# A change to a kernel

A Trainium2 kernel in Tile. Each change is traced through the code before it is run; then its result is given, and at the end why.

## The inputs

From the reference program:

~~~python
D_MODEL = 1024
BATCH = 1
SEQ = 256
DEPTH = 1
HEAD_DIM = 64
N_HEADS_A = D_MODEL // (2 * HEAD_DIM)
N_HEADS_B = D_MODEL // (2 * HEAD_DIM)
WIDTH_A = N_HEADS_A * HEAD_DIM
WIDTH_B = N_HEADS_B * HEAD_DIM
MIX_WIDTH = WIDTH_A + WIDTH_B
N_IDX_HEADS = 8
IDX_DIM = 64
TOPK_MAX = 256
D_FF = 2816
N_BUCKETS = 32
MAX_DISTANCE = 128
SPARSE_BLOCK = 32
SB_BLOCK = 128
N_SUBLAYERS = 3
N_MOD = 3 * N_SUBLAYERS
EPS = 1e-6
IN_SIZES = [WIDTH_A, WIDTH_A, WIDTH_A, N_IDX_HEADS * IDX_DIM, IDX_DIM, N_IDX_HEADS,
            WIDTH_B, WIDTH_B, WIDTH_B]
IN_COLS = sum(IN_SIZES)
IN_SPLITS = list(np.cumsum(IN_SIZES)[:-1])
FOURIER_GROUPS = 4
FOURIER_WIDTH = D_MODEL // 2
FOURIER_GROUP_DIM = FOURIER_WIDTH // FOURIER_GROUPS
MLA_HEADS = 8
QK_NOPE_DIM = 64
QK_ROPE_DIM = 32
V_HEAD_DIM = (D_MODEL // 2) // MLA_HEADS
Q_LORA_RANK = 384
KV_LORA_RANK = 256
Q_BLOCK = 128
ROPE_THETA = 10000.0
NORM_EPS = 1e-6
N_ADA = 9
SPLIT_1 = FOURIER_WIDTH
SPLIT_2 = SPLIT_1 + Q_LORA_RANK
def setup_inputs(seed=0):
    out = dict(first_inputs(seed))
    for name, value in second_inputs(seed + 1).items():
        if name != "x":
            out[name + "_2"] = value
    return out
def setup_inputs(seed=0):
    import zlib
    import numpy as np
    out = dict(_drawn_inputs(seed))
    spreads = {}
    factors = {'g_out_a': 5.218,
     'g_out_b': 5.179,
     'ada_b_2': 4.914,
     'ffn1_norm_2': 8.0,
     'mix_norm_2': 8.0,
     'q_norm_2': 8.0,
     'w_q_up_2': 8.0,
     'kv_norm_2': 8.0,
     'w_kv_up_2': 3.713,
     'w_mla_out_2': 3.765,
     'ffn2_norm_2': 55.033,
     'final_norm_2': 8.753}
    for name, (base, spread) in spreads.items():
        noise = np.random.default_rng([zlib.crc32(name.encode()), seed]).standard_normal(out[name].shape)
        drawn = base * np.exp(spread * noise) if base else spread * noise
        out[name] = __import__('jax').numpy.asarray(drawn.astype(out[name].dtype))
    for name, factor in factors.items():
        out[name] = (out[name] * factor).astype(out[name].dtype)
    return out
~~~

## The kernel

This version passes the check below. Parts that the changes do not touch are left out, as marked.

~~~python
import math
from contextlib import ExitStack
import numpy as np
import concourse.bass as bass
import concourse.bass_isa as bass_isa
import concourse.tile as tile
from concourse import mybir
from concourse._compat import with_exitstack
F32 = mybir.dt.float32
F32R = mybir.dt.float32r
I32 = mybir.dt.int32
AF = mybir.ActivationFunctionType
OP = mybir.AluOpType
AX = mybir.AxisListType
D = 1024
S = 256
# ... lines 17 to 20 left out
LOW = -3.0e38
TAKEN = -3.3e38
# ... lines 23 to 43 stand in the diff
    def __init__(self, chunk, lo, n):
        self.chunk, self.lo, self.n = chunk, lo, n
        self.left = chunk.users
# ... lines 47 to 69 left out
        self.acc = None
        self.nxt = None
        self.ready = False
@with_exitstack
def body(ctx: ExitStack, tc: tile.TileContext, I, K, out, upto=99):
    nc = tc.nc
    PE, ACT, DVE, POOL = nc.tensor, nc.scalar, nc.vector, nc.gpsimd
# ... lines 77 to 80 left out
    const = ctx.enter_context(tc.tile_pool(name="const", bufs=1))
    rawp = ctx.enter_context(tc.tile_pool(name="rawp", bufs=RAWS))
    wp = ctx.enter_context(tc.tile_pool(name="wp", bufs=PIECES))
# ... lines 84 to 88 left out
    def bank(tag):
        cnt[0] += 1
        return ps.tile([128, 512], F32, tag=tag, name=f"{tag}_{cnt[0]}", bufs=4 if tag == "acc" else 2)
    ctx.enter_context(tc.manual_schedule())
    h = const.tile([128, 2, D], F32, name="h")
    nTh = const.tile([128, 2, 8, 128], F32R, name="nTh")
    nTl = const.tile([128, 2, 8, 128], F32R, name="nTl")
# ... lines 96 to 104 left out
    W = {}
# ... lines 106 to 111 left out
    def mat_chunks(key, ap, kt, c0, n, users, k00=0):
# ... lines 113 to 118 left out
        W[key] = [p for c in cs for p in c.pieces]
# ... lines 120 to 125 left out
        order = gcs[0] + gcs[1] + dcs[0] + dcs[1]
# ... lines 127 to 130 left out
        S0, A0 = vecs["S", 0], vecs["A", 0]
# ... lines 132 to 137 left out
        order = group(0)
# ... lines 139 to 198 left out
    items = [(c, i) for c in loads for i in range(c.steps)]
# ... lines 200 to 228 left out
    calm = [False]
    share = [0, 0]
    def vec_init(v):
        settle()
        v.acc = T(accp, [128, 1024], F32, "acc")
# ... lines 234 to 328 left out
    def tick(n=1, eng=None):
        st["debt"] = min(st["debt"] + n, n + DEBT[min(phase[0], 5)])
        while st["debt"] > 0 and not blocked():
            st["debt"] -= step(eng)
        if calm[0]:
            settle(1)
    phase = [0]
    def close():
        calm[0] = False
        for v in phase_vecs[phase[0]]:
            while not vecs[v].ready:
                assert not blocked(), "modulation waits for room"
                step()
        settle()
        phase[0] += 1
    def need(p, eng=None):
        while p.h is None:
            assert not blocked(), "weights wait for room"
# ... lines 347 to 351 left out
    def mm3(o, ah, al, bh, bl, first, last):
        PE.matmul(o, ah, bh, start=first, stop=False)
        PE.matmul(o, al, bh, start=False, stop=False)
        PE.matmul(o, ah, bl, start=False, stop=last)
    def run(gen, n):
        for _ in range(n):
# ... lines 358 to 370 stand in the diff
        POOL.tensor_scalar(v, ssum[:, 0:1], ssum[:, 1:2], add, op0=OP.add, op1=OP.add)
        POOL.tensor_tensor(r, v, mhalf, op=OP.pow)
        return r
    def squares(src, ssum, c, n=512):
# ... lines 375 to 384 left out
        G = mod["G"]
# ... lines 386 to 412 left out
        POOL.tensor_scalar(diag, ident, r, 1.0, op0=OP.mult, op1=OP.mult)
# ... lines 414 to 422 left out
    def affine(t, q, src):
# ... lines 424 to 431 left out
        hi, lo = nTh[:, t, 2 * q:2 * q + 2, :], nTl[:, t, 2 * q:2 * q + 2, :]
        n3 = n.rearrange("p (a b) -> p a b", b=128)
        DVE.tensor_copy(hi, n3)
        DVE.tensor_tensor(lo, n3, hi.bitcast(F32), op=OP.subtract)
    def split_T(hi, lo, pt, n):
        src = pt[:, :n].rearrange("p (a b) -> p a b", b=128)
        ACT.activation(hi, src, AF.Copy)
        DVE.tensor_tensor(lo, src, hi.bitcast(F32), op=OP.subtract)
    def ffn(key, post, late):
# ... lines 441 to 447 stand in the diff
                for j in range(j0, j1):
                    p = W[key, "gu", b][j]
# ... lines 450 to 454 left out
                if j1 == 4:
                    hh = T(fp, [128, 512], F32, "hh")[:, 0:256]
                    ACT.activation(hh, o[:, 0:256], AF.Silu)
# ... lines 458 to 465 stand in the diff
                cnt[0] += 1
                hT[b] = [fp.tile([128, 2, 256], F32R, tag=f"ht{i}", name=f"ht{i}_{cnt[0]}", bufs=HTS) for i in "hl"]
                return hT[b]
            def tr(t, b):
                hh = hs[t, b]
                pt = bank("tr")
                for i in range(2):
                    PE.transpose(pt[:, i * 128:(i + 1) * 128], hh[:, i * 128:(i + 1) * 128], ident)
                hi, lo = hT[b] if t else halves(b)
                ts = slice(t * 128, (t + 1) * 128)
                split_T(hi[:, :, ts], lo[:, :, ts], pt, 256)
# ... lines 477 to 508 left out
            def dn(t, b, tk=True, part=(0, 2), cols=(0, 2)):
# ... lines 510 to 521 left out
                if tk:
                    tick()
# ... lines 524 to 548 stand in the diff
            for b in range(AHEAD if late is None else 2, NB - 1):
                calm[0] = b < NB - 2
                if late is None and b == AHEAD + 3:
                    drain(an)
# ... lines 553 to 567 left out
            if key == "f3":
                gub(b, 0, 2), dn(0, b - 1), gub(b, 2, 4, False)
                dn(1, b - 2)
                dn(0, b, False)
# ... lines 572 to 593 stand in the diff
    rows_in = T(nrm, [40, 128], F32, "xq")
    ACT.dma_start(rows_in[0:8, :], I["c"].rearrange("o (k p) -> (o k) p", p=128))
# ... lines 596 to 601 left out
    POOL.affine_select(out=ident, in_=ident, compare_op=OP.not_equal, fill=1.0, base=0,
                       pattern=[[-1, 128]], channel_multiplier=1)
# ... lines 604 to 608 left out
    pt = bank("tr")
# ... lines 610 to 612 left out
    def opening(gub, dn):
        with tc.tile_pool(name="start", bufs=1) as sp:
# ... lines 615 to 682 left out
    def angles():
        with tc.tile_pool(name="angles", bufs=1) as sp:
# ... lines 685 to 724 left out
    acc = ffn("f0", True, None)
    if upto == 1:
        drain(update(1, acc, True))
# ... lines 728 to 746 stand in the diff
        for p in pieces:
            need(p)
            for kk in range(p.n):
                PE.matmul(o, p.h[:, kk, ws], xh(k), start=k == 0, stop=False)
                PE.matmul(o, p.l[:, kk, ws], xh(k), start=False, stop=False)
                PE.matmul(o, p.h[:, kk, ws], xl(k), start=False, stop=k == n - 1)
# ... lines 753 to 768 stand in the diff
        for k, p in enumerate(W[key]):
            need(p)
            for c in range(2):
# ... lines 772 to 779 stand in the diff
                tc.tile_pool(name="m2", bufs=4) as m2:
            big = lambda shape, dt=F32: T(m4, shape, dt, "m4")
            tmp = lambda n: T(m2, [128, 768], F32, "tmp")[:, :n]
            relb = T(m1, [32, 8], F32, "relb")
            nc.sync.dma_start(relb, I["rel_bias"])
            oneh = tmp(384)[:32]
# ... lines 786 to 791 left out
            def head(i):
                return 2 * (i % 4) + i // 4
            def place(i):
                return slice((i // 4) * 64, (i // 4) * 64 + 64), i % 4
# ... lines 796 to 808 left out
            causal = T(m1, [128, 256], F32, "causal")
            POOL.memset(causal, 0.0)
            POOL.affine_select(out=causal, in_=causal, compare_op=OP.is_ge, fill=LOW, base=128,
# ... lines 812 to 827 stand in the diff
                PE.transpose(o[:, :72], kw[:, t * 128:(t + 1) * 128], ident[:72, :72])
# ... lines 829 to 834 left out
                kin = tmp(128)
# ... lines 836 to 838 left out
                return kin
            def ki_T(t, kin):
# ... lines 841 to 887 stand in the diff
                for i in range(8):
                    m8 = T(m2, [128, 8], F32, "m8")
                    DVE.max(m8, sc[t])
                    DVE.match_replace(sc[t], in_to_replace=m8, in_values=sc[t], imm_value=TAKEN)
                    if i % 2:
                        yield
                DVE.tensor_scalar(sc[t], sc[t], -3.2e38, -BIG, op0=OP.is_gt, op1=OP.mult)
                DVE.tensor_tensor(keep[t], sc[t], causal[:, 256 - w:256], op=OP.add)
                yield
            bias = []
            def load_bias():
                q = len(bias)
# ... lines 900 to 920 stand in the diff
                PE.matmul(zB[:, 0:256].rearrange("p (e t) -> p e t", e=2), identr, after.unsqueeze(1).to_broadcast([128, 2, 128]), start=False, stop=True,
                          skip_group_check=True)
                L = tmp(768)
# ... lines 924 to 940 left out
            def sb_o(g, zB, aT):
                for e in range(2):
                    hs = slice(head(2 * g + e) * 64, head(2 * g + e) * 64 + 64)
                    o0 = zB[:, 256 + e * 64:256 + e * 64 + 64]
                    o1 = zB[:, 384 + e * 64:384 + e * 64 + 64]
                    PE.matmul(o0, aT[:, e * 256:e * 256 + 128], vb[:, 0, hs], start=True, stop=True)
# ... lines 947 to 955 stand in the diff
                r = T(nrm, [128, 1], F32, "rs")
                DVE.tensor_scalar(v, ssum[:, 0:1], 1.0 / 512, EPS, op0=OP.mult, op1=OP.add)
# ... lines 958 to 961 left out
                pt = bank("tr")
# ... lines 963 to 966 left out
            def logits(t, h0):
                nh = 4 - 2 * t
                w = 128 * (t + 1)
# ... lines 970 to 976 stand in the diff
                lg = tmp(512)
# ... lines 978 to 987 left out
            def weigh(t, h0, p, o, v):
# ... lines 989 to 995 left out
                for e in range(nh):
                    hs = slice(head(h0 + e) * 64, head(h0 + e) * 64 + 64)
# ... lines 998 to 1000 left out
                yield
            den = {t: T(m1, [128, 8], F32, f"den{t}") for t in range(2)}
# ... lines 1003 to 1025 stand in the diff
                exps(*seq[i], *lgs[i])
            def do_T(i):
                t, h0 = seq[i]
                if h0 == 0:
                    ops[t] = bank("acc")
                wgs[i] = weigh(t, h0, lgs.pop(i)[0], ops[t], va)
                run(wgs[i], 1)
            def do_V(i):
                drain(wgs.pop(i))
            def do_n(i):
                t = i // 2
                if i % 2 == 0:
                    if not oa:
                        oa.append(big([128, 2, 512]))
                    DVE.reciprocal(rec[t], den[t])
# ... lines 1041 to 1047 stand in the diff
            def products(t, part):
                if part == "wob":
                    accs[t] = [bank("acc"), bank("acc")]
# ... lines 1051 to 1076 stand in the diff
        leave()
        return
    late = between(acc, True)
    acc = ffn("f1", True, late)
    if upto == 3:
        drain(update(1, acc, True))
        leave()
        return
    late = between(acc, True)
    acc = ffn("f2", False, late)
    if upto == 4:
        drain(update(1, acc, False))
        leave()
        return
    late = between(acc, False)
    def mix2(late):
        with tc.tile_pool(name="x4", bufs=11) as x4, tc.tile_pool(name="x1", bufs=1) as x1p, \
                tc.tile_pool(name="x2", bufs=3) as x2:
# ... lines 1095 to 1107 left out
            def rope(dst, src, t, heads):
# ... lines 1109 to 1113 left out
                DVE.tensor_tensor(a[:, :, 16:32], x1, s, op=OP.mult)
                DVE.tensor_tensor(dst[:, :, 0:16], x1, c, op=OP.mult)
# ... lines 1116 to 1126 stand in the diff
                squares(o2[:, 0:128], ssum, 2, 128)
                ms = T(nrm, [128, 2], F32, "ms2")
# ... lines 1129 to 1136 left out
                DVE.scalar_tensor_tensor(l[:, 384:512], o[:, 384:512], r[:, 1:2], gl[:, 384:512], op0=OP.mult, op1=OP.mult)
# ... lines 1138 to 1147 stand in the diff
            def lat_T(t):
                l = lat[t]
                pt = bank("tr")
                for i in range(3):
                    PE.transpose(pt[:, i * 128:(i + 1) * 128], l[:, i * 128:(i + 1) * 128], ident)
                split_T(qlh[:, t], qll[:, t], pt, 384)
                pt = bank("tr")
# ... lines 1155 to 1161 stand in the diff
                    need(p)
                    for c in range(2):
# ... lines 1164 to 1173 stand in the diff
                    for c in range(2):
# ... lines 1175 to 1199 stand in the diff
                for s in range(2):
                    PE.matmul(o, U[:, s, g * 128:(g + 1) * 128], cs[:, s, :], start=s == 0, stop=s == 1)
                ab = tmp(512)
                ACT.activation(ab, o, AF.Copy)
                return ab
            fo = [None, None]
            def four2(g, ab):
                if g % 2 == 0:
                    fo[0] = bank("tr")
                o = fo[0][:, (g % 2) * 256:(g % 2) * 256 + 256]
                PE.matmul(o, cd[:, 0:128], ab[:, 0:256], start=True, stop=False)
                PE.matmul(o, cd[:, 128:256], ab[:, 256:512], start=False, stop=True)
                if g % 2:
# ... lines 1213 to 1228 stand in the diff
                        if ct % 2 == 0:
                            o = bank("gu")
                        column(W[f"g{nme}{c}"], ct, o[:, (ct % 2) * 256:(ct % 2) * 256 + 256],
                               lambda k: nTh[:, :, k, :], lambda k: nTl[:, :, k, :], ct == 3)
                        if ct == 0:
                            th[nme][c] = big([128, 4, 256])
# ... lines 1235 to 1259 stand in the diff
                        o = bank("acc")
                    column(W[key], ct, o[:, (ct % 2) * 256:(ct % 2) * 256 + 256], lambda k: xh[:, k, :],
                           lambda k: xl[:, k, :], ct == 7)
# ... lines 1263 to 1279 stand in the diff
                              kT[h0 // 4][:, h0 % 4 + e, :],
                              start=True, stop=True)
                nm = T(x2, [128, 2], F32, "nm")
                DVE.tensor_reduce(nm, o.rearrange("p (e s) -> p e s", s=256), op=OP.max, axis=AX.X, negate=True)
                p = tmp(512)
                for e in range(2):
                    ACT.activation(p[:, e * 256:(e + 1) * 256], o[:, e * 256:(e + 1) * 256], AF.Exp, bias=nm[:, e:e + 1],
                                   accum_out=den[t][:, h0 + e:h0 + e + 1])
                return p
            def weigh(t, h0, p, o):
                pt = bank("tr")
                for i in range(4):
                    PE.transpose(pt[:, i * 128:(i + 1) * 128], p[:, i * 128:(i + 1) * 128], ident)
                pT = tmp(512)
                ACT.activation(pT, pt, AF.Copy)
                yield
                for e in range(2):
# ... lines 1297 to 1355 stand in the diff
        drain(update(1, acc, False))
        leave()
        return
    late = between(acc, False)
# ... lines 1360 to 1363 left out
        POOL.tensor_scalar(mod["F"], mod["F"], 32.0, 1.0, op0=OP.mult, op1=OP.mult)
    def final(t):
        w = T(accp, [128, 1024], F32, "acc")
        DVE.scalar_tensor_tensor(w, h[:, t, :], rst[t], mod["F"], op0=OP.mult, op1=OP.mult)
# ... lines 1368 to 1372 left out
        F = mod["F"]
# ... lines 1374 to 1379 left out
            DVE.tensor_tensor(u, accs[min(i, 1)][:, c0 % 512:c0 % 512 + c1 - c0], mod["G"][:, cs], op=OP.mult)
# ... lines 1381 to 1389 left out
        POOL.tensor_tensor(r, v, mhalf, op=OP.pow)
# ... lines 1391 to 1405 left out
    th = 2 * np.pi * (np.outer(s, s) % 256) / 256
# ... lines 1407 to 1423 left out
    arrays, I, K = {}, {}, {}
# ... lines 1425 to 1432 left out
        I[n] = ap
    for n, a in tables().items():
        arrays[n] = np.ascontiguousarray(a)
        K[n] = nc.dram_tensor(n, a.shape, F32, kind="ExternalInput").ap()
# ... lines 1437 to 1441 left out
~~~

## The check

Each version is built for the chip and then run in the instruction-level simulator with its race detector on. The run must end, and the outputs must be finite and agree with the reference within bounds. A version can fail by a data race, a semaphore race, a deadlock, NaN or inf, wrong values, a read of memory that it has not written, or a refusal by the build. The simulator fills memory that was never written with NaN and refuses most reads of bytes that still belong to an earlier tile. Tile gives a tile its slot at its first write; tiles of one tag take their slots in the order in which the code first writes them, while other ready work may be reordered; a deadlock over slots is found when the kernel is built.

## Change 1, to the kernel above

~~~diff
--- before.py
+++ after.py
@@ -23,21 +23,14 @@
 PIECES = 10
 AHEAD = 3
 MORE = 3
-ORDER1 = "z c z t q q t c q q s t s o z d o k c z t s k t o x k c k s c o L g C L E T g L t L b E E T V t T t L E t b h t t V t T b t n b E L t T V n V t E h V T a t V a p n a p a t n u u u t p t p r t t r t t r u m t m r"
-S0 = 3
-S1 = 2
-START1 = 1
-LVA = (1, 0, 0, 1)
-LVB = (1, 0, 1, 9)
-Q1 = 1
-Q2 = 2
+END = {0: "AA.dd.AA.BBT.B.eeuBuuuxffgUgmhm..h", 2: "AA.dd.AA.BBT.B.eeuBuuuxffgUgmhm..h", 3: "AA.dd.AA.BBT.B.eeuBuuuxffgUgmhm..h"}
+START = {2: "lAA.AA,,lBBTl.lBBdldlCCU.CC.ee.DDV.DD.ff.", 3: "lAA.AA,,lBBTl.lBBdldlCCU.CC.ee.DDV.DD.ff.", 5: "llAA.lAAl,,BBT.BBdldlCCU.CC.ee.DDV.DD.ff."}
+MIX1 = "3.lAlA.AA..lBlB.BlB.l.PDD.DD..FF.FF..w.X2Q.iiQ.Q.jjQ.ReG.eG.eG.eG.eeyK.dK.dK.dK.dzc.q.z.q.sq.ocszo.k.q..ccczk.xdsk.k.s.oLogCLEgTLh.LEbE.b.V.TE.L.VTnb..TL.b..ETV.V.ET.nhV.Vana..a.a.unupp.pup.rur.mmr.r..."
+MIX2 = "..lAlAA.A.l.BB.NFlF.FlF.l.PDD.DD..EE.IXGG.GG..yvyvw.vw.vw.w.ppp.pp.rrr.rr.a.hha.a.hha.a.a.a.a.sfsTf.fsTf.VfsTf.VTVnfOsf.sTb.b.sTb.Vb.sTVb.Tb.VVnb.Ob.mm.mm.mm.mm.Cxx.xx.xx.xx.uuuuzz.zz.zMz.Mzz."
 RAWS = 6
 HTS = 3
 DEBT = [3, 1, 3, 2, 0, 2]
-LATE = {2: (1, 0, 0, 1, 1, 1, 1), 3: (1, 0, 0, 1, 1, 1, 1), 5: (2, 1, 1, 0, 0, 0, 1)}
-START2 = 2
 ROOM1 = (2, 24)
-FILL = ((1, 1, 1, 1, 1, 1, 0, 0, 0, 1), (1, 1, 1, 1, 1, 0, 1, 1, 0, 1))
 WIDE = {0: 3, 2: 0, 3: 0, 5: 0}
 EXTRA = {3: 4}
 class Piece:
@@ -358,13 +351,26 @@
             if next(gen, "end") == "end":
                 return False
         return True
-    def every(gen, *ns):
-        for n in ns:
-            run(gen, n)
-            yield
     def drain(gen):
         for _ in gen:
             pass
+    def play(order, gens, acts):
+        count = {}
+        for x in order:
+            i = count.get(x, 0)
+            count[x] = i + 1
+            if x in gens:
+                run(gens[x], 1)
+            elif x in acts:
+                acts[x](i)
+            elif x in ".,":
+                tick(1, POOL if x == "," else None)
+            else:
+                share[0] = int(x)
+        for x, g in gens.items():
+            assert not run(g, 1), "parts left of " + x
+    def lazy(f, *args):
+        yield from f(*args)
     def rstd_of(ssum, add):
         v = T(nrm, [128, 1], F32, "ms")
         r = T(nrm, [128, 1], F32, "rs")
@@ -441,7 +447,7 @@
         with tc.tile_pool(name=key, bufs=2) as fp, ExitStack() as fx:
             acc = {}
             gus, hs, hT = {}, {}, {}
-            def gu(t, b, j0, j1, tk=True):
+            def gu(t, b, j0, j1):
                 if j0 == 0:
                     gus[t, b] = bank("gu")
                 o = gus[t, b]
@@ -458,8 +464,6 @@
                     hs[t, b] = hh
                     if t == 0 or b < NB - 1:
                         times(t, b)
-                if tk:
-                    tick()
             def times(t, b):
                 DVE.tensor_tensor(hs[t, b], hs[t, b], gus[t, b][:, 256:512], op=OP.mult)
             def halves(b):
@@ -524,25 +528,12 @@
             if late is None:
                 opening(gub, dn)
             else:
-                L = LATE[phase[0]]
-                run(late, L[0])
-                gu(0, 0, 0, 2)
-                run(late, L[1])
-                gu(0, 0, 2, 4, False)
-                run(late, L[2])
-                tick(2, POOL)
-                run(late, L[3])
-                gu(0, 1, 0, 2, False), tr(0, 0)
-                run(late, L[4])
-                tick(1)
-                run(late, L[5])
-                gu(0, 1, 2, 4, False)
-                dn(0, 0, False, (0, 1))
-                run(late, L[6])
-                dn(0, 0, False, (1, 2))
-                drain(late)
-                gu(1, 0, 0, 2, False), tr(0, 1), tick(), gu(1, 0, 2, 4), dn(0, 1)
-                gu(1, 1, 0, 2, False), tr(1, 0), tick(), gu(1, 1, 2, 4), dn(1, 0)
+                acts = {"A": lambda i: gu(0, 0, i, i + 1), "B": lambda i: gu(0, 1, i, i + 1),
+                        "C": lambda i: gu(1, 0, i, i + 1), "D": lambda i: gu(1, 1, i, i + 1),
+                        "T": lambda i: tr(0, 0), "U": lambda i: tr(0, 1), "V": lambda i: tr(1, 0),
+                        "d": lambda i: dn(0, 0, False, (i, i + 1)), "e": lambda i: dn(0, 1, False, (i, i + 1)),
+                        "f": lambda i: dn(1, 0, False, (i, i + 1))}
+                play(START[phase[0]], {"l": late}, acts)
             mp = fx.enter_context(tc.tile_pool(name=key + "r", bufs=MORE))
             more[:] = mp, WIDE[phase[0]], ends[phase[0]], "more", WIDE[phase[0]]
             load_more()
@@ -572,22 +563,12 @@
                 drain(update(0, acc[0], post))
                 last_tile(acc[1], lambda c: [dn(1, e, False, cols=(c, c + 1)) for e in (b - 1, b)])
             else:
-                gu(0, b, 0, 2), dn(0, b - 1), gu(0, b, 2, 4)
-                gu(1, b, 0, 2, False), tr(0, b), tick(), gu(1, b, 2, 3), dn(0, b, False)
-                fin0 = update(0, acc[0], post)
-                run(fin0, 1)
-                gu(1, b, 3, 4, False)
-                drain(fin0)
-                times(1, b)
-                dn(1, b - 2, False), dn(1, b - 1, False, (0, 1))
-                tr(1, b)
-                dn(1, b - 1, False, (1, 2))
-                m0 = modulated(0)
-                run(m0, 1)
-                dn(1, b, False, (0, 1))
-                drain(m0)
-                tick(2)
-                dn(1, b, False, (1, 2))
+                acts = {"A": lambda i: gu(0, b, i, i + 1), "B": lambda i: gu(1, b, i, i + 1),
+                        "T": lambda i: tr(0, b), "U": lambda i: tr(1, b), "x": lambda i: times(1, b),
+                        "d": lambda i: dn(0, b - 1, False, (i, i + 1)), "e": lambda i: dn(0, b, False, (i, i + 1)),
+                        "f": lambda i: dn(1, b - 2, False, (i, i + 1)), "g": lambda i: dn(1, b - 1, False, (i, i + 1)),
+                        "h": lambda i: dn(1, b, False, (i, i + 1))}
+                play(END[phase[0] - 1], {"u": lazy(lambda: update(0, acc[0], post)), "m": lazy(modulated, 0)}, acts)
             assert st["more"] == 0
             more.clear()
             return acc[1]
@@ -728,19 +709,18 @@
         leave()
         return
     late = between(acc, True)
-    def unit(t, key, n, o, aside=None):
+    def unit(t, key, n, tag, end):
+        o = bank(tag)
         k = 0
-        for p in W[key]:
+        for i, p in enumerate(W[key]):
             need(p)
             for kk in range(p.n):
-                mm3(o, nTh[:, t, k, :], nTl[:, t, k, :], p.h[:, kk, :], p.l[:, kk, :], k == 0, k == 7)
+                mm3(o[:, :n], nTh[:, t, k, :], nTl[:, t, k, :], p.h[:, kk, :], p.l[:, kk, :], k == 0, k == 7)
                 k += 1
-                if k % 4 == 0 and n > 256:
-                    tick()
             done(p)
-            if aside is not None:
-                run(aside, 1)
-        tick()
+            if i == len(W[key]) - 1:
+                end(o)
+            yield
     def column(pieces, ct, o, xh, xl, last):
         ws = ct if isinstance(ct, slice) else slice(ct * 128, ct * 128 + 128)
         k, n = 0, sum(p.n for p in pieces)
@@ -753,16 +733,16 @@
                 k += 1
             if last:
                 done(p)
-    def stationary(key, dst, scale):
+    def stationary(key, make, dst, scale):
+        dst[key] = make()
         for ct in range(4):
             if ct % 2 == 0:
                 o = bank("gu")
             oo = o[:, (ct % 2) * 256:(ct % 2) * 256 + 256]
             column(W[key], ct, oo, lambda k: nTh[:, :, k, :], lambda k: nTl[:, :, k, :], ct == 3)
             if ct % 2 == 1:
-                ACT.activation(dst[:, ct - 1:ct + 1, :], o.rearrange("p (a b) -> p a b", b=256), AF.Copy,
+                ACT.activation(dst[key][:, ct - 1:ct + 1, :], o.rearrange("p (a b) -> p a b", b=256), AF.Copy,
                                scale=scale)
-            tick()
             yield
     def out_part(t, accs, key, oh, ol, first, last):
         n = len(W[key])
@@ -772,8 +752,6 @@
                 cs = slice(c * 512, (c + 1) * 512)
                 mm3(accs[c], oh(t, k), ol(t, k), p.h[:, 0, cs], p.l[:, 0, cs], first and k == 0, last and k == n - 1)
             done(p)
-            if k % 2:
-                tick()
             yield
     def mix1(late):
         with tc.tile_pool(name="m4", bufs=8) as m4, tc.tile_pool(name="m1", bufs=1) as m1, \
@@ -812,16 +790,13 @@
                                pattern=[[-1, 256]], channel_multiplier=1)
             kiT = T(m1, [128, 256], F32, "kiT")
             wi = T(m1, [128, 2, 8], F32, "wi")
-            def proj_v(t, key, dst, aside=None):
-                o = bank("gu")
-                unit(t, key, 512, o, aside)
-                ACT.activation(dst[:, t, :], o, AF.Copy)
+            def proj_v(t, key, dst):
+                return unit(t, key, 512, "gu", lambda o: ACT.activation(dst[:, t, :], o, AF.Copy))
             def proj_kiwi():
                 o = bank("gu")
                 column(W["kiwi"], slice(0, 72), o[:72, :256], lambda k: nTh[:, :, k, :], lambda k: nTl[:, :, k, :], True)
                 kw = tmp(256)[:72]
                 ACT.activation(kw, o[:72, :256], AF.Copy)
-                tick()
                 return kw
             def proj_ki(t, kw):
                 o = bank("tr")
@@ -841,47 +816,31 @@
                 pt = bank("tr")
                 PE.transpose(pt[:, :128], kin, ident)
                 ACT.activation(kiT[:, t * 128:(t + 1) * 128], pt[:, :128], AF.Copy)
-            share[0] = S0
-            tick(START1)
-            run(late, 1)
-            proj_v(0, "va", va, every(late, *LVA))
-            proj_v(0, "vb", vb, every(late, *LVB))
-            drain(late)
-            ACT.preload_act_table_set("natural_log_exp_and_others")
-            proj_v(1, "va", va), proj_v(1, "vb", vb)
-            kw = proj_kiwi()
-            calm[0] = True
-            share[0] = S1
-            qiT = big([128, 4, 256])
-            qi = stationary("qi", qiT, 1.0)
-            run(qi, Q1)
-            kin = [proj_ki(t, kw) for t in range(2)]
-            run(qi, Q2)
-            ki_T(0, kin[0]), ki_T(1, kin[1])
-            drain(qi)
-            pb = bank("tr")
-            PE.matmul(pb[:8, :384], relb, oneh, start=True, stop=True)
-            bsb = tmp(384)[:8]
-            DVE.tensor_copy(bsb, pb[:8, :384])
+            P = {}
+            make = lambda: big([128, 4, 256])
+            projs = {x: stationary(key, make, P, scale) for x, key, scale in
+                     (("Q", "qi", 1.0), ("G", "qb", 0.125), ("K", "kb", 1.0), ("q", "qa", 0.125), ("k", "ka", 1.0))}
             bdr = dram.tile([8, 128, 384], F32, name="bdr")
-            nc.sync.dma_start(bdr, bsb.unsqueeze(1).to_broadcast([8, 128, 384]))
-            qbT, kbT = big([128, 4, 256]), big([128, 4, 256])
-            qb, kb = stationary("qb", qbT, 0.125), stationary("kb", kbT, 1.0)
+            def spread_bias():
+                pb = bank("tr")
+                PE.matmul(pb[:8, :384], relb, oneh, start=True, stop=True)
+                bsb = tmp(384)[:8]
+                DVE.tensor_copy(bsb, pb[:8, :384])
+                nc.sync.dma_start(bdr, bsb.unsqueeze(1).to_broadcast([8, 128, 384]))
             sc = {0: T(m1, [128, 128], F32, "sc0"), 1: T(m1, [128, 256], F32, "sc1")}
-            for t, nh in ((1, 2), (0, 4)):
+            def index(i):
+                t, nh, h0 = (1, 2, 2 * i) if i < 4 else (0, 4, 4 * i - 16)
                 w = 512 // nh
-                for h0 in range(0, 8, nh):
-                    o = bank("acc")
-                    for e in range(nh):
-                        pr, ct = place(h0 + e)
-                        PE.matmul(o[:, e * w:(e + 1) * w], qiT[pr, ct, t * 128:(t + 1) * 128], kiT[pr, 0:w],
-                                  start=True, stop=True)
-                    rl = tmp(512)
-                    ACT.activation(rl, o, AF.Relu)
-                    for e in range(nh):
-                        DVE.scalar_tensor_tensor(sc[t], rl[:, e * w:(e + 1) * w], wi[:, t, head(h0 + e):head(h0 + e) + 1],
-                                                 sc[t] if h0 + e else causal[:, 256 - w:256], op0=OP.mult, op1=OP.add)
-                    run(qb, 1)
+                o = bank("acc")
+                for e in range(nh):
+                    pr, ct = place(h0 + e)
+                    PE.matmul(o[:, e * w:(e + 1) * w], P["qi"][pr, ct, t * 128:(t + 1) * 128], kiT[pr, 0:w],
+                              start=True, stop=True)
+                rl = tmp(512)
+                ACT.activation(rl, o, AF.Relu)
+                for e in range(nh):
+                    DVE.scalar_tensor_tensor(sc[t], rl[:, e * w:(e + 1) * w], wi[:, t, head(h0 + e):head(h0 + e) + 1],
+                                             sc[t] if h0 + e else causal[:, 256 - w:256], op0=OP.mult, op1=OP.add)
             keep = {t: T(m1, [128, 128 + 128 * t], F32R, f"keep{t}") for t in range(2)}
             def choose(t):
                 w = 128 * (t + 1)
@@ -900,21 +859,14 @@
                 bias.append(big([128, 4, 256]))
                 nc.sync.dma_start(bias[q], bass.AP(tensor=bdr.tensor, offset=bdr.offset + 127 + q * 128 * 384,
                                                 ap=[[383, 128], [2 * 128 * 384, 4], [1, 256]]))
-            load_bias()
-            ch = [choose(1), choose(0)]
-            drain(qb)
-            while run(kb, 1):
-                run(ch[0], 1)
-            qaT, kaT = big([128, 4, 256]), big([128, 4, 256])
-            qa, ka = stationary("qa", qaT, 0.125), stationary("ka", kaT, 1.0)
-            ob = big([128, 2, 512])
+            ob = []
             def sb_z(g):
                 zA, zB = bank("acc"), bank("acc")
                 for e in range(2):
                     pr, ct = place(2 * g + e)
-                    PE.matmul(zA[:, e * 256:(e + 1) * 256], kbT[pr, ct, 0:128], qbT[pr, ct, 0:256],
+                    PE.matmul(zA[:, e * 256:(e + 1) * 256], P["kb"][pr, ct, 0:128], P["qb"][pr, ct, 0:256],
                               start=e == 0, stop=False, skip_group_check=True)
-                    PE.matmul(zB[:, e * 128:(e + 1) * 128], kbT[pr, ct, 128:256], qbT[pr, ct, 128:256],
+                    PE.matmul(zB[:, e * 128:(e + 1) * 128], P["kb"][pr, ct, 128:256], P["qb"][pr, ct, 128:256],
                               start=e == 0, stop=False, skip_group_check=True)
                 PE.matmul(zA.rearrange("p (e t) -> p e t", e=2)[:, :, 0:128], identr, after.unsqueeze(1).to_broadcast([128, 2, 128]), start=False, stop=True,
                           skip_group_check=True)
@@ -947,9 +899,10 @@
                     PE.matmul(o1, aT[:, e * 256 + 128:e * 256 + 256], vb[:, 0, hs], start=True, stop=False)
                     PE.matmul(o1, aT[:, 512 + e * 128:512 + e * 128 + 128], vb[:, 1, hs], start=False, stop=True)
                 h0 = head(2 * g)
-                DVE.tensor_copy(ob.rearrange("p t (h d) -> p t h d", d=64)[:, :, h0:h0 + 3:2, :],
+                DVE.tensor_copy(ob[0].rearrange("p t (h d) -> p t h d", d=64)[:, :, h0:h0 + 3:2, :],
                                 zB[:, 256:512].rearrange("p (t e d) -> p t e d", t=2, e=2))
             def head_norm(t, o, gi, k0, gob):
+                o = o[0]
                 ssum = T(nrm, [128, 2], F32, "ss")
                 squares(o[:, t, :], ssum, 0)
                 v = T(nrm, [128, 1], F32, "ms")
@@ -970,7 +923,7 @@
                 o = bank("gu")
                 for e in range(nh):
                     pr, ct = place(h0 + e)
-                    PE.matmul(o[:, e * w:(e + 1) * w], qaT[pr, ct, t * 128:(t + 1) * 128], kaT[pr, ct, 0:w],
+                    PE.matmul(o[:, e * w:(e + 1) * w], P["qa"][pr, ct, t * 128:(t + 1) * 128], P["ka"][pr, ct, 0:w],
                               start=e == 0, stop=False, skip_group_check=True)
                 PE.matmul(o.rearrange("p (e s) -> p e s", s=w), identr, keep[t].unsqueeze(1).to_broadcast([128, nh, w]),
                           start=False, stop=True, skip_group_check=True)
@@ -1003,23 +956,29 @@
             rec = {t: T(m1, [128, 8], F32, f"rec{t}") for t in range(2)}
             seq = [(0, 0), (0, 4), (1, 0), (1, 2), (1, 4), (1, 6)]
             z, a, lgs, wgs, ops, norms, accs, fin = {}, {}, {}, {}, {}, {}, {}, {}
-            gob = []
+            gob, kw, kin = [], [], {}
             oa = []
             def do_z(g):
                 z[g] = sb_z(g)
             def do_s(g):
                 a[g] = sb_a(g, *z[g])
             def do_o(g):
+                if g == 0:
+                    ob.append(big([128, 2, 512]))
                 sb_o(g, z[g][1], a.pop(g))
             def do_x(_):
                 load_bias()
                 gob.append(big([128, 2, 512]))
                 for i, nme in enumerate(("g_out_a", "g_out_b")):
                     nc.sync.dma_start(gob[0][:, i, :], I[nme].partition_broadcast(128))
-            def do_C(_):
-                share[0] = 0
-                close()
-            hb = [head_norm(t, ob, 1, 4, gob) for t in range(2)]
+            def do_w(_):
+                kw.append(proj_kiwi())
+            def do_i(t):
+                kin[t] = proj_ki(t, kw[0])
+            def do_j(t):
+                ki_T(t, kin.pop(t))
+            def do_X(_):
+                calm[0] = True
             def do_L(i):
                 lgs[i] = logits(*seq[i])
             def do_E(i):
@@ -1041,7 +1000,7 @@
                     DVE.tensor_tensor(oa[0][:, t, :].rearrange("p (h d) -> p h d", d=64),
                                       ops[t].rearrange("p (h d) -> p h d", d=64),
                                       rec[t].unsqueeze(2).to_broadcast([128, 8, 64]), op=OP.mult)
-                    norms[t] = head_norm(t, oa[0], 0, 0, gob)
+                    norms[t] = head_norm(t, oa, 0, 0, gob)
                     run(norms[t], 1)
                 else:
                     drain(norms[t])
@@ -1051,26 +1010,17 @@
                 b = 4 if part == "wob" else 0
                 yield from out_part(t, accs[t], part, lambda t, k: nTh[:, t, b + k, :], lambda t, k: nTl[:, t, b + k, :],
                                     b == 4, b == 0)
-            def later(f):
-                yield from f()
-            gens = {"q": qa, "k": ka, "c": ch[1], "d": ch[0], "b": products(0, "wob"), "a": products(0, "woa"),
-                    "p": products(1, "wob"), "r": products(1, "woa"),
-                    "u": later(lambda: update(0, accs[0], True)), "m": later(lambda: modulated(0)),
-                    "g": hb[0], "h": hb[1]}
-            acts = {"z": do_z, "s": do_s, "o": do_o, "x": do_x, "C": do_C, "L": do_L, "E": do_E, "T": do_T, "V": do_V,
-                    "n": do_n, "t": lambda _: tick()}
-            count = {}
-            for x in ORDER1.split():
-                i = count.get(x, 0)
-                count[x] = i + 1
-                if x in gens:
-                    run(gens[x], 1)
-                else:
-                    acts[x](i)
-            for g in gens.values():
-                drain(g)
-            acc1 = accs[1]
-            return acc1
+            gens = {"l": late, "A": proj_v(0, "va", va), "B": proj_v(0, "vb", vb), "D": proj_v(1, "va", va),
+                    "F": proj_v(1, "vb", vb), "c": choose(0), "d": choose(1), "b": products(0, "wob"),
+                    "a": products(0, "woa"), "p": products(1, "wob"), "r": products(1, "woa"),
+                    "u": lazy(lambda: update(0, accs[0], True)), "m": lazy(modulated, 0),
+                    "g": head_norm(0, ob, 1, 4, gob), "h": head_norm(1, ob, 1, 4, gob), **projs}
+            acts = {"P": lambda _: ACT.preload_act_table_set("natural_log_exp_and_others"), "w": do_w, "X": do_X,
+                    "i": do_i, "j": do_j, "R": lambda _: spread_bias(), "e": index, "y": lambda _: load_bias(),
+                    "z": do_z, "s": do_s, "o": do_o, "x": do_x, "C": lambda _: close(), "L": do_L, "E": do_E, "T": do_T,
+                    "V": do_V, "n": do_n}
+            play(MIX1, gens, acts)
+            return accs[1]
     acc = mix1(late)
     if upto == 2:
         drain(update(1, acc, True))
@@ -1116,11 +1066,9 @@
                 DVE.tensor_tensor(dst[:, :, 16:32], x2_, c, op=OP.mult)
                 DVE.tensor_tensor(dst[:, :, 0:16], dst[:, :, 0:16], a[:, :, 0:16], op=OP.subtract)
                 DVE.tensor_tensor(dst[:, :, 16:32], dst[:, :, 16:32], a[:, :, 16:32], op=OP.add)
-            def latents(t, aside=None):
-                o = bank("gu")
-                unit(t, "z1a", 512, o, aside)
-                o2 = bank("acc")
-                unit(t, "z1b", 160, o2[:, :160])
+            zs = {}
+            def latents(t):
+                o, o2 = zs.pop((t, "z1a")), zs.pop((t, "z1b"))
                 ssum = T(nrm, [128, 4], F32, "ss4")
                 squares(o[:, 0:384], ssum, 0, 384)
                 squares(o[:, 384:512], ssum, 1, 128)
@@ -1138,10 +1086,10 @@
                 DVE.scalar_tensor_tensor(l[:, 512:640], o2[:, 0:128], r[:, 1:2], gl[:, 512:640], op0=OP.mult, op1=OP.mult)
                 rope(kr[:, t:t + 1, :], o2[:, 128:160].unsqueeze(1), t, 1)
                 lat[t] = l
-            def four_in(t, aside=None):
-                o = bank("gu")
-                unit(t, "uf", 512, o, aside)
-                ACT.activation(U[:, t, :], o, AF.Copy)
+            def fours(t):
+                return unit(t, "uf", 512, "gu", lambda o: ACT.activation(U[:, t, :], o, AF.Copy))
+            def lats(t, key, n, tag):
+                return unit(t, key, n, tag, lambda o: zs.update({(t, key): o}))
             qlh, qll = big([128, 2, 3, 128], F32R), big([128, 2, 3, 128], F32R)
             kl2 = big([128, 2, 2, 2, 128], F32R)
             klh, kll = kl2[:, 0], kl2[:, 1]
@@ -1155,7 +1103,10 @@
                 for i in range(2):
                     PE.transpose(pt[:, i * 128:(i + 1) * 128], l[:, 384 + i * 128:512 + i * 128], ident)
                 split_T(klh[:, t], kll[:, t], pt, 256)
+            v = []
             def up(t):
+                if not v:
+                    v.append(big([128, 2, 512]))
                 qs[t], ks[t] = big([128, 8, 96]), big([128, 8, 96])
                 oq = [bank("acc"), bank("acc")]
                 for k, p in enumerate(W["qup"]):
@@ -1164,10 +1115,12 @@
                         mm3(oq[c][:, :384], qlh[:, t, k, :], qll[:, t, k, :], p.h[:, 0, c * 384:(c + 1) * 384],
                             p.l[:, 0, c * 384:(c + 1) * 384], k == 0, k == 2)
                     done(p)
+                    if k < 2:
+                        yield
                 for c in range(2):
                     ACT.activation(qs[t][:, c * 4:c * 4 + 4, :], oq[c][:, :384].rearrange("p (a b) -> p a b", b=96),
                                    AF.Copy, scale=float(96 ** -0.5))
-                tick()
+                yield
                 ok = [bank("acc"), bank("acc")]
                 for k, p in enumerate(W["kvup"]):
                     need(p)
@@ -1175,25 +1128,17 @@
                         mm3(ok[c], klh[:, t, k, :], kll[:, t, k, :], p.h[:, 0, c * 512:(c + 1) * 512],
                             p.l[:, 0, c * 512:(c + 1) * 512], k == 0, k == 1)
                     done(p)
+                    if k < 1:
+                        yield
                 for c in range(2):
                     o3 = ok[c].rearrange("p (a b) -> p a b", b=128)
                     ACT.activation(ks[t][:, c * 4:c * 4 + 4, 0:64], o3[:, :, 0:64], AF.Copy)
-                    DVE.tensor_copy(v[:, t, c * 256:(c + 1) * 256].rearrange("p (a b) -> p a b", b=64), o3[:, :, 64:128])
+                    DVE.tensor_copy(v[0][:, t, c * 256:(c + 1) * 256].rearrange("p (a b) -> p a b", b=64), o3[:, :, 64:128])
                 DVE.tensor_copy(ks[t][:, :, 64:96], kr[:, t:t + 1, :].to_broadcast([128, 8, 32]))
                 qr = tmp(256).rearrange("p (a b) -> p a b", b=32)
                 rope(qr, qs[t][:, :, 64:96], t, 8)
                 DVE.tensor_copy(qs[t][:, :, 64:96], qr)
-                tick()
-            tick(START2)
-            run(late, 1)
-            latents(0, every(late, 1, 0, 0, 1))
-            four_in(0, every(late, 1, 0, 1, 9))
-            drain(late)
-            ACT.preload_act_table_set("exp_and_others")
-            latents(1)
-            calm[0] = True
-            four_in(1)
-            lat_T(0)
+                yield
             fTh, fTl = big([128, 4, 256], F32R), big([128, 4, 256], F32R)
             def four1(g):
                 o = bank("acc")
@@ -1213,16 +1158,6 @@
                     src = fo[0].rearrange("p (a b) -> p a b", b=256)
                     ACT.activation(fTh[:, g - 1:g + 1, :], src, AF.Copy)
                     DVE.tensor_tensor(fTl[:, g - 1:g + 1, :], src, fTh[:, g - 1:g + 1, :].bitcast(F32), op=OP.subtract)
-            ab = four1(0)
-            lat_T(1)
-            for g in range(4):
-                nxt = four1(g + 1) if g < 3 else None
-                four2(g, ab)
-                ab = nxt
-                tick()
-            v = big([128, 2, 512])
-            up(0)
-            up(1)
             def gates(nme):
                 for c in range(2):
                     for ct in range(4):
@@ -1235,25 +1170,18 @@
                         if ct % 2:
                             ACT.activation(th[nme][c][:, ct - 1:ct + 1, :], o.rearrange("p (a b) -> p a b", b=256),
                                            AF.Tanh, scale=0.5)
-                        tick()
                         yield
-            qT = [big([96, 4, 256]) for _ in range(2)]
-            kT = [big([96, 4, 256]) for _ in range(2)]
-            def head_T(src, dst, t):
+            heads_T = {}
+            def head_T(src, name, t):
+                if t == 0:
+                    heads_T[name] = [big([96, 4, 256]) for _ in range(2)]
+                dst = heads_T[name]
                 for c in range(2):
                     pt = bank("tr")
                     for i in range(4):
                         PE.transpose(pt[:96, i * 128:(i + 1) * 128], src[t][:, c * 4 + i, :], ident)
                     ACT.activation(dst[c][:, :, t * 128:(t + 1) * 128],
                                    pt[:96, :].rearrange("p (a b) -> p a b", b=128), AF.Copy)
-            ga = gates("a")
-            run(ga, 1)
-            head_T(ks, kT, 0)
-            head_T(qs, qT, 0)
-            run(ga, 2)
-            head_T(ks, kT, 1)
-            head_T(qs, qT, 1)
-            drain(ga)
             def gated(key, nme, xh, xl):
                 for ct in range(8):
                     if ct % 2 == 0:
@@ -1263,17 +1191,12 @@
                     if ct % 2:
                         w = th[nme][ct // 4][:, ct % 4 - 1:ct % 4 + 1, :]
                         DVE.scalar_tensor_tensor(w, w, 1.0, o.rearrange("p (a b) -> p a b", b=256), op0=OP.add, op1=OP.mult)
-                        tick()
                     yield
-            gb = gates("b")
-            def filler():
-                yield from gated("wf", "a", fTh, fTl)
-                yield from gb
-            fl = filler()
             den = {t: T(x1p, [128, 8], F32, f"xden{t}") for t in range(2)}
             rec = {t: T(x1p, [128, 8], F32, f"xrec{t}") for t in range(2)}
-            oTh, oTl = big([128, 4, 256], F32R), big([128, 4, 256], F32R)
+            oT = []
             def scores(t, h0):
+                qT, kT = heads_T["q"], heads_T["k"]
                 o = bank("gu")
                 for e in range(2):
                     PE.matmul(o[:, e * 256:(e + 1) * 256], qT[h0 // 4][:, h0 % 4 + e, t * 128:(t + 1) * 128],
@@ -1297,59 +1220,63 @@
                     hs = slice((h0 + e) * 64, (h0 + e + 1) * 64)
                     for s in range(2):
                         i = e * 2 + s
-                        PE.matmul(o[:, hs], pT[:, i * 128:(i + 1) * 128], v[:, s, hs], start=s == 0, stop=s == 1)
+                        PE.matmul(o[t][:, hs], pT[:, i * 128:(i + 1) * 128], v[0][:, s, hs], start=s == 0, stop=s == 1)
                 yield
-            def attend(t):
-                o = bank("acc")
-                p = scores(t, 0)
-                prev = None
-                for i, h0 in enumerate(range(0, 8, 2)):
-                    run(fl, FILL[t][2 * i])
-                    nxt = scores(t, h0 + 2) if h0 < 6 else None
-                    wg = weigh(t, h0, p, o)
-                    run(wg, 1)
-                    run(fl, FILL[t][2 * i + 1])
-                    if prev is not None:
-                        drain(prev)
-                    prev = wg
-                    p = nxt
-                run(fl, FILL[t][8])
-                drain(prev)
+            probs, wgs, outs, ovs, abs_, accs = {}, {}, {}, {}, {}, {}
+            def do_s(i):
+                probs[i] = scores(i // 4, i % 4 * 2)
+            def do_T(i):
+                t = i // 4
+                wgs[i] = weigh(t, i % 4 * 2, probs.pop(i), outs)
+                run(wgs[i], 1)
+            def do_V(i):
+                if i % 4 == 0:
+                    outs[i // 4] = bank("acc")
+                drain(wgs.pop(i))
+            def do_n(t):
                 DVE.reciprocal(rec[t], den[t])
-                ov = tmp(512)
-                DVE.tensor_tensor(ov.rearrange("p (h d) -> p h d", d=64), o.rearrange("p (h d) -> p h d", d=64),
+                ovs[t] = tmp(512)
+                DVE.tensor_tensor(ovs[t].rearrange("p (h d) -> p h d", d=64), outs[t].rearrange("p (h d) -> p h d", d=64),
                                   rec[t].unsqueeze(2).to_broadcast([128, 8, 64]), op=OP.mult)
-                run(fl, FILL[t][9])
+            def do_O(t):
+                if not oT:
+                    oT.extend(big([128, 4, 256], F32R) for _ in range(2))
+                ov = ovs.pop(t)
                 pt = bank("tr")
                 for i in range(4):
                     PE.transpose(pt[:, i * 128:(i + 1) * 128], ov[:, i * 128:(i + 1) * 128], ident)
                 ts = slice(t * 128, (t + 1) * 128)
-                split_T(oTh[:, :, ts], oTl[:, :, ts], pt, 512)
-            attend(0)
-            attend(1)
-            drain(fl)
-            for ct, _ in enumerate(gated("wm", "b", oTh, oTl)):
-                if ct % 2:
-                    a, b = (th[nme][ct // 4][:, ct % 4 - 1:ct % 4 + 1, :] for nme in "ab")
-                    DVE.tensor_tensor(b, b, a, op=OP.add)
-                    b = b.rearrange("p k (t q) -> p t k q", t=2)
-                    hi, lo = nTh[:, :, ct - 1:ct + 1, :], nTl[:, :, ct - 1:ct + 1, :]
-                    ACT.activation(hi, b, AF.Copy)
-                    DVE.tensor_tensor(lo, b, hi.bitcast(F32), op=OP.subtract)
-            close()
-            accs = {0: [bank("acc"), bank("acc")]}
-            o0 = out_part(0, accs[0], "wo2", lambda t, k: nTh[:, t, k, :], lambda t, k: nTl[:, t, k, :], True, True)
-            drain(o0)
-            fin0 = update(0, accs[0], False)
-            accs[1] = [bank("acc"), bank("acc")]
-            o1 = out_part(1, accs[1], "wo2", lambda t, k: nTh[:, t, k, :], lambda t, k: nTl[:, t, k, :], True, True)
-            drain(fin0)
-            run(o1, 5)
-            m0 = modulated(0)
-            run(m0, 1)
-            run(o1, 1)
-            drain(m0)
-            drain(o1)
+                split_T(oT[0][:, :, ts], oT[1][:, :, ts], pt, 512)
+            def mixed():
+                for ct, _ in enumerate(gated("wm", "b", *oT)):
+                    if ct % 2:
+                        a, b = (th[nme][ct // 4][:, ct % 4 - 1:ct % 4 + 1, :] for nme in "ab")
+                        DVE.tensor_tensor(b, b, a, op=OP.add)
+                        b = b.rearrange("p k (t q) -> p t k q", t=2)
+                        hi, lo = nTh[:, :, ct - 1:ct + 1, :], nTl[:, :, ct - 1:ct + 1, :]
+                        ACT.activation(hi, b, AF.Copy)
+                        DVE.tensor_tensor(lo, b, hi.bitcast(F32), op=OP.subtract)
+                    yield
+            def products(t):
+                accs[t] = [bank("acc"), bank("acc")]
+                yield from out_part(t, accs[t], "wo2", lambda t, k: nTh[:, t, k, :], lambda t, k: nTl[:, t, k, :], True, True)
+            def do_v(g):
+                abs_[g] = four1(g)
+            def do_w(g):
+                four2(g, abs_.pop(g))
+            def do_h(i):
+                head_T((ks, qs)[i % 2], "kq"[i % 2], i // 2)
+            def do_X(_):
+                calm[0] = True
+            gens = {"l": late, "A": lats(0, "z1a", 512, "gu"), "B": lats(0, "z1b", 160, "acc"),
+                    "D": lats(1, "z1a", 512, "gu"), "E": lats(1, "z1b", 160, "acc"), "F": fours(0), "G": fours(1),
+                    "p": up(0), "r": up(1), "a": gates("a"), "b": gates("b"), "f": lazy(gated, "wf", "a", fTh, fTl),
+                    "m": mixed(), "x": products(0), "z": products(1), "u": lazy(lambda: update(0, accs[0], False)),
+                    "M": lazy(modulated, 0)}
+            acts = {"P": lambda _: ACT.preload_act_table_set("exp_and_others"), "N": lambda _: latents(0),
+                    "O": do_O, "X": do_X, "y": lat_T, "v": do_v, "w": do_w, "h": do_h, "s": do_s, "T": do_T, "V": do_V,
+                    "n": do_n, "I": lambda _: latents(1), "C": lambda _: close()}
+            play(MIX2, gens, acts)
             return accs[1]
     acc = mix2(late)
     if upto == 5:
~~~

### Trace

**Step 1. Hunks in order.**
- Constants: the old order and `LATE`/`FILL` tables go; the strings `END`, `START`, `MIX1`, `MIX2` come.
- `play` and `lazy` replace `every`. `play` runs one generator part or one action per character, and `.` and `,` tick.
- `gu` loses its own tick; the start and end of `ffn` become strings (tags gu, tr, acc).
- `unit` is a generator that allocates its own bank (gu or acc) and calls `end(o)` on the last piece.
- `stationary` allocates its `big` tile at its first part, into `P`; `out_part` loses its ticks.
- mix1: the projections become generator parts or actions; `index`, `ob`, `kw`, `kin` become actions; `head_norm` takes a list.
- mix2: latents, `up`, head transposes, attention, `mixed` and products become parts. `weigh` now takes the dict `outs` and writes `o[t]`.

**Step 2. Are the generators exhausted?**
`play` ends with `assert not run(g, 1), "parts left of " + x`. A generator with n yields needs at least n letters. `stationary` yields 4, and MIX1 has 4 each of Q, G, K, q, k. `choose` yields 4 in its loop and 1 after it: c appears 5 times and d 5 times. `up` yields 2+1+1+1 = 5 (its `k == 2` and `k == 1` lasts give 3 and 2 pieces): `ppp.pp` and `rrr.rr` are 5 each. `gates` and `gated` yield 8: a, b, f and m each occur 8 times in MIX2. START has 4 each of A to D and 2 each of d, e, f. `late`, `update` and `modulated` are left out, but the orders agree with each other: 6 l, 4 u, 2 of the modulated letter. No assertion is seen to fire. Letters in `acts` are not covered by it; nothing checks how many of those there are.

**Step 3. END and START.**
In START the order `AA.AA ... T ... dd` puts `tr(0, 0)` after the fourth A, which makes `hs`, and the d parts after T. U follows CC, V follows D. In END, `BBT.B.eeuBuuux` makes `hs[1,b]` at the fourth B, and x multiplies it afterwards; U comes after x, h after U. For the last b, `times(1, b)` is skipped inside `gu` and supplied by x. Each read has its writer ahead.

**Step 4. mix1, moved names.**
Is `ob[0]` read before it exists? `do_o(0)` appends it, and the first g comes after o3 (`oLog`); closed. `kw[0]` is appended by w, ahead of `ii`. `kin` is filled by i and popped by j. `P["qi"]` is complete at the fourth Q, just before `ReG`. `P["kb"]` is complete at the fourth K, before z0 in `dzc`.

Stick-breaking banks: z0 and z1 take four acc tiles. Then `sq.ocszo` runs s0, o0, s1, z2, o1, so o0 retires z0's pair before z2 writes. z3 follows o1.

**Step 5. mix1 attention, counted.**
From `oLogCLEgTLh.LEbE.b.V.TE.L.VTnb..TL.b..ETV.V.ET.nhV.Vana`: six each of L, E, T, V. V0 and V1 stand before n0, which divides `ops[0]`; V2 to V5 stand before n2 in `hV.Vana`, which divides `ops[1]`. All eight heads of each tile are written first. The mix1 order holds.

**Step 6. mix2, early part.**
`BB.N`: `latents(0)` pops `zs` after the A and B units ended, and `EE.I` does the same for t = 1. `yvyvw.vw.vw.w` gives each `four2` its `abs_`. `v` is created by the first p; `heads_T` at h0 and h1, after `rr` ends, so `ks` and `qs` exist for both t. The bodies of `tmp` and `big` in mix2 are left out.

**Step 7. mix2 attention, first half.**
The string is `sfsTf.fsTf.VfsTf.VTVnfO`. By hand:
- s0 f s1 T0 f
- f s2 T1 f
- V0 f s3 T2 f
- V1 T3 V2 n0 f O0

The s count is 4 and the T count is 4, but V occurs only three times ahead of n. The removed `attend` drained `prev` for i = 1, 2, 3 and once more after the loop: four drains before `DVE.reciprocal`. Is the fourth hidden elsewhere? `do_T` does only `run(wgs[i], 1)`, which stops at the `yield` before the matmuls. `do_n` contains no drain. Nothing closes it.

**Step 8. What n0 reads.**
`do_V(0)` sets `outs[0] = bank("acc")`, a `[128, 512]` F32 tile. V0 writes columns 0:128, V1 128:256, V2 256:384, from `hs = slice((h0 + e) * 64, ...)`. n0 then reads `outs[t].rearrange("p (h d) -> p h d", d=64)`, all 512 columns. Columns 384:512 (heads 6 and 7) have had no write in this tile. Their writer, V3, is the next V in `sTb.b.sTb.Vb`, after n0 and O0. Dependencies follow traced order, so V3 is ordered after the read.

The slot belonged to earlier acc tiles (`up`, `four1`, `gated`), so those bytes are an earlier tile's leftovers.

**Step 9. Second half.**
`sTb.b.sTb.Vb.sTVb.Tb.VVnb.Ob` has four V letters, which are indices 3, 4, 5, 6. V4 creates `outs[1]`; V7 never runs, so n1 again reads columns 384:512 unwritten. `wgs` is not in `gens`, so no assertion notices the leftover.

**Step 10. Does the late V3 close a slot cycle at build?**
pT3 now lives until V3, past s4, s5, T4, s6, T5. If `tmp` lies in `x2` with `bufs=3`, T5's pT would wait for pT3. V3 is on TensorE and needs pT3, `outs[0]` and `v[0]`, which `up` wrote long before. The TensorE work in front (scores 6, transposes of p5, the third b part) needs p5, a free gu bank and a free tr bank, none of them held behind that write. `gated` only takes other acc slots. No cycle is seen, though the allocation line is left out, so a build deadlock remains possible.

**Step 11. Weighing.**
The missing V before `n` in MIX2 is certain on every schedule: the divide of `outs[0]` reads a quarter of a PSUM tile that nothing has written. It is met in simulation before wrong values could be compared. A slot deadlock is the lesser possibility. The forecast is a refused read of unwritten bytes.

Verdict before the run: it reads memory that it has not written, or goes out of bounds (chance of passing: 4 in 100).

### Result

The version read memory that it had not written, or went out of bounds.

~~~text
RuntimeError: Attempt to read data for psum tensor acc_1605_9092 (id: 235) accessed memory that's potentially conflicting with
  - acc_1523_8612 (line 84, id: 214)
~~~

## Trying a fix

Steps 7 and 8 find this fault. Tile acc_1605_9092 is likely `outs[0]`, whose columns 384:512 `do_n(0)` reads before V3; acc_1523_8612 is likely the slot's earlier tile. Inserting the missing V before the first n also moves V4 to V7 ahead of the second, curing step 9.

~~~diff
--- before.py
+++ after.py
@@ -27,5 +27,5 @@
 START = {2: "lAA.AA,,lBBTl.lBBdldlCCU.CC.ee.DDV.DD.ff.", 3: "lAA.AA,,lBBTl.lBBdldlCCU.CC.ee.DDV.DD.ff.", 5: "llAA.lAAl,,BBT.BBdldlCCU.CC.ee.DDV.DD.ff."}
 MIX1 = "3.lAlA.AA..lBlB.BlB.l.PDD.DD..FF.FF..w.X2Q.iiQ.Q.jjQ.ReG.eG.eG.eG.eeyK.dK.dK.dK.dzc.q.z.q.sq.ocszo.k.q..ccczk.xdsk.k.s.oLogCLEgTLh.LEbE.b.V.TE.L.VTnb..TL.b..ETV.V.ET.nhV.Vana..a.a.unupp.pup.rur.mmr.r..."
-MIX2 = "..lAlAA.A.l.BB.NFlF.FlF.l.PDD.DD..EE.IXGG.GG..yvyvw.vw.vw.w.ppp.pp.rrr.rr.a.hha.a.hha.a.a.a.a.sfsTf.fsTf.VfsTf.VTVnfOsf.sTb.b.sTb.Vb.sTVb.Tb.VVnb.Ob.mm.mm.mm.mm.Cxx.xx.xx.xx.uuuuzz.zz.zMz.Mzz."
+MIX2 = "..lAlAA.A.l.BB.NFlF.FlF.l.PDD.DD..EE.IXGG.GG..yvyvw.vw.vw.w.ppp.pp.rrr.rr.a.hha.a.hha.a.a.a.a.sfsTf.fsTf.VfsTf.VTVVnfOsf.sTb.b.sTb.Vb.sTVb.Tb.VVnb.Ob.mm.mm.mm.mm.Cxx.xx.xx.xx.uuuuzz.zz.zMz.Mzz."
 RAWS = 6
 HTS = 3
~~~

V0 to V3 now precede n0, and V4 to V7 precede n1, each V after its own T, so all 512 columns of both output tiles are written. If `tmp` has three slots, recounting the live p, pT and ov tiles never exceeds three. The `acc` order is unchanged. What remains is a second fault hidden behind the first, perhaps in the left-out tick bookkeeping; a pass is expected. Chance of passing: 88 in 100.

The patched version passed the check.

The run confirms the count: with `VTVVnfO` the version passes, so both output tiles are fully written before their divides and the build finds no slot cycle; the patched version was not run on a chip. The patch cures the fault: V3 to V6 each move one V letter earlier, and V7, which had no letter before, takes the last one. That `tmp` has three slots, and which tile each message name belongs to, were guesses at left-out lines. `play` still checks no letter counts of `acts`.

## Why change 1 failed

The deciding rule is the check's own: most reads of bytes that still belong to an earlier tile are refused, and the divide's read is one of them. That n needs four drains comes from the code: the removed `attend` did three in its loop and one after it, before `DVE.reciprocal`.

A chip would be harmed: PSUM keeps old data, so heads 6 and 7 would take stale sums, without an error (not run).

The trace in hindsight. Step 7 decided it, by counting V against s and T in `sfsTf.fsTf.VfsTf.VTVnfO` and comparing with the drains of the removed `attend`; step 8 turned the missing one into columns 384:512. The counts of steps 2 and 9 hold on recount: eight f, b and m in `MIX2`, five c and five d in `MIX1`, V indices 3 to 6 in the second half. The second fault that step 9 named, n1 without V7, is gone from the patched version. Step 10 saw no slot cycle but left a build deadlock possible, because the line that places `tmp` in a pool is left out; the simulator message shows that the build found none. Step 2's letter counts for `late`, `update` and `modulated` rested on left-out bodies; the passing run fits them.

To carry over. When loops become a schedule string, count for each letter how many plays precede the action that consumes its result, and include the drain that stood after the old loop; an assertion over generators does not cover letters that are plain actions.
